# A change to a kernel

A Trainium2 kernel in Tile. Each change is traced through the code before it is run; then its result is given, and at the end why.

## The inputs

From the reference program:

~~~python
D_MODEL = 1024
BATCH = 1
SEQ = 256
DEPTH = 1
CHUNK = 64
EXPAND = 2
E_A = EXPAND * D_MODEL // 2
E_B = EXPAND * D_MODEL // 2
A_GROUPS = 8
A_BLOCK = 128
B_GROUPS = 8
CONV_WIDTH = 31
PLE_DIM = 256
NORM_EPS = 1e-6
LN_EPS = 1e-5
N_IN = 3 * E_A + 3 * E_B + 2 * D_MODEL
SPLIT_IDX = [E_A, 2 * E_A, 3 * E_A, 3 * E_A + E_B, 3 * E_A + 2 * E_B,
             3 * E_A + 3 * E_B, 3 * E_A + 3 * E_B + D_MODEL]
HEAD_DIM = 64
N_HEADS_A = 8
N_HEADS_B = 8
D_A = N_HEADS_A * HEAD_DIM
D_B = N_HEADS_B * HEAD_DIM
N_IDX_HEADS = 8
IDX_DIM = 64
D_RNN = 512
N_RNN_BLOCKS = 8
RNN_BLOCK = D_RNN // N_RNN_BLOCKS
CONV_WIDTH_2 = 4
LRU_C = 8.0
D_FF = 4 * D_MODEL
MOBA_BLOCK = 256
MOBA_TOPK = 3
DSA_MAX_TOPK = 256
Q_BLOCK = 128
N_BUCKETS = 32
MAX_DISTANCE = 128
N_BRANCHES = 3
N_ATTN_HEADS = N_HEADS_A + N_HEADS_B
EPS = 1e-6
NEG = -1e30
D_IN = sum(IN_SPLITS)
IN_OFFSETS = tuple(int(o) for o in np.cumsum(IN_SPLITS)[:-1])
_drawn_inputs = setup_inputs
def setup_inputs(seed=0):
    out = dict(first_inputs(seed))
    for name, value in second_inputs(seed + 1).items():
        if name != "x":
            out[name + "_2"] = value
    return out
def setup_inputs(seed=0):
    import zlib
    import numpy as np
    out = dict(_drawn_inputs(seed))
    spreads = {}
    factors = {'b_in': 3.315,
     'a_ln_g': 3.936,
     'a_ln_b': 6.404,
     'b_conv_b': 4.24,
     'b_gn_g': 3.392,
     'b_gn_b': 6.577,
     'ple_norm_g': 9.977,
     'b_r_2': 8.0,
     'b_i_2': 7.289,
     'a_bs': 2.895}
    for name, (base, spread) in spreads.items():
        noise = np.random.default_rng([zlib.crc32(name.encode()), seed]).standard_normal(out[name].shape)
        drawn = base * np.exp(spread * noise) if base else spread * noise
        out[name] = __import__('jax').numpy.asarray(drawn.astype(out[name].dtype))
    for name, factor in factors.items():
        out[name] = (out[name] * factor).astype(out[name].dtype)
    return out
~~~

## The kernel

This version passes the check below. Parts that the changes do not touch are left out, as marked.

~~~python
import math
from collections import deque
import numpy as np
import concourse.bass as bass
import concourse.tile as tile
from concourse import mybir
from concourse.masks import make_identity
from concourse._compat import with_exitstack
F32 = mybir.dt.float32
F32R = mybir.dt.float32r
AF = mybir.ActivationFunctionType
ALU = mybir.AluOpType
# ... lines 13 to 16 left out
S = 256
D = 1024
NEG = -1e30
GONE = -3e38
TAPS = 31
SCALAR_TAPS = 24
NF = 383
VEC = {}
_n = 0
for _name, _c in (
    ("norm_g", 8), ("lam", 4), ("b_in", 64), ("conv_w", TAPS * 8), ("conv_b", 8), ("gn_g", 8), ("gn_b", 8),
    ("ple_g", 8), ("final_g", 8), ("mix_g", 8), ("conv_w2", 16), ("conv_b2", 4), ("b_r", 4), ("b_i", 4),
    ("mlp_g", 8),
):
    VEC[_name] = _n
    _n += _c
NVEC = _n
NVEC0 = VEC["b_in"]
LOADS, SPLITS = 4, 4
AHEAD = 0.8
SLACK = 1.0
FIRST = 1.0
WARM = 9
HEAD = 'x0 x1 w0 x2 x3 s0 w1 x4 x5 x6 x7 w2 s1 w3'.split()
SPLIT2 = (0,)
LEAD = 2
FULL = ()
class Landed:
    def __init__(self):
        self.writes, self.reads, self.tags, self.before = {}, {}, {}, {}
    @staticmethod
    def span(ap):
        dims = [tuple(d) for d in ap.ap]
        lo = ap.offset % dims[0][0] if dims[0][0] > 0 else ap.offset
# ... lines 51 to 57 stand in the diff
        name = ap.tensor.name
        t = self.latest(self.reads.get(name, ()), *self.span(ap), unit)
        old = self.before.get(name)
        if old:
            t = max([t] + [self.latest(log.get(old, ()), 0, 1 << 30, unit) for log in (self.writes, self.reads)])
        return t
    def put(self, ap, t, unit):
        lo, hi = self.span(ap)
        w = self.writes.setdefault(ap.tensor.name, [])
        w[:] = [e for e in w if not (lo <= e[0] and e[1] <= hi)] + [(lo, hi, t, unit)]
    def read(self, ap, t, unit):
        lo, hi = self.span(ap)
        r = self.reads.setdefault(ap.tensor.name, [])
        r[:] = [e for e in r if not (lo <= e[0] and e[1] <= hi and e[3] is unit)] + [(lo, hi, t, unit)]
    def pool(self, pool, bufs):
        def tile(shape, dtype, tag, name, **k):
            t = pool.tile(shape, dtype, tag=tag, name=name, **k)
            old = self.tags.setdefault((id(pool), tag), [])
            n = k.get("bufs", bufs)
            if len(old) >= n:
                self.before[t.tensor.name] = old[-n]
            old.append(t.tensor.name)
# ... lines 80 to 87 stand in the diff
            aps = [v for v in (*a, *k.values()) if isinstance(v, bass.AP)]
            outs = [k["out"] if "out" in k else a[0]] + [v for n, v in k.items() if n == "accum_out"]
            begin = max([self.now] + [self.landed.at(v, self) for v in aps] + [self.landed.idle(o, self) for o in outs])
            self.now = begin + self.price(name, a, k, outs[0], aps)
            for v in aps:
                self.landed.read(v, self.now + 0.15, self)
            for o in outs:
                self.landed.put(o, self.now + self.lag, self)
            return op(*a, **k)
        return call
def _size(ap):
    n = 1
    for _, c in list(ap.ap)[1:]:
        n *= c
    return n
def _in_psum(ap):
    return ap.space == PSUM
def price_pe(name, a, k, out, aps):
    n = _size(out)
    if name == "transpose":
        return 0.107
    if a[2].dtype == F32R:
        return n / 2400 + 0.002
    return 4 * max(n, 128) / 2400
def price_dve(name, a, k, out, aps):
    n = max(_size(v) for v in aps)
    if name == "reciprocal":
        return 0.07 + n / 120
    if name in ("tensor_scalar", "tensor_copy"):
        two = not any(_in_psum(v) for v in aps)
        return 0.067 + n / (1920 if two else 960) + 0.06 * any(isinstance(v, bass.AP) for v in a[2:4])
# ... lines 119 to 129 left out
            t += 1.3
        return t
def price_pool(name, a, k, out, aps):
    if name == "memset":
        return 0.05 + _size(out) / 1150
    return 1.05 if name == "dma_start" else 0.3 + _size(out) * 0.165
def price_dma(name, a, k, out, aps):
    return 0.05 + _size(out) * 512 / 360e3
class Group:
    def __init__(self, w, nh, x, evac, cols=512, tok=False, pre=None, full=False):
        self.w, self.nh, self.x, self.evac = w, nh, x, evac
        self.cols, self.tok, self.pre, self.full = cols, tok, pre, full
        self.nk = 1024 // cols
class Chain:
    def __init__(self, rank, steps, after, ready):
        self.rank, self.steps, self.after, self.ready = rank, deque(steps), list(after), ready
        self.first = True
@with_exitstack
def tile_kernel(ctx, tc, xT, pT, vec, rows, ws, relx, onehot, wri, w_in, w_pa, w_pb, w_out,
                w_gate, w_ple, w_in2, w_kw, w_pa2, w_pb2, w_pc2, w_o, w_up, w_down, out):
    nc = tc.nc
    ctx.enter_context(tc.manual_schedule())
    cst = ctx.enter_context(tc.tile_pool(name="cst", bufs=1))
    raws = ctx.enter_context(tc.tile_pool(name="raws", bufs=4))
    wsp = ctx.enter_context(tc.tile_pool(name="wsp", bufs=5))
    act = ctx.enter_context(tc.tile_pool(name="act", bufs=23))
    tmp = ctx.enter_context(tc.tile_pool(name="tmp", bufs=4))
    psa = ctx.enter_context(tc.tile_pool(name="psa", bufs=4, space=PSUM))
    psx = ctx.enter_context(tc.tile_pool(name="psx", bufs=4, space=PSUM))
    scr = ctx.enter_context(tc.tile_pool(name="scr", bufs=1, space=DRAM))
    landed = Landed()
# ... lines 161 to 172 stand in the diff
        k = len(chains)
        while k and chains[k - 1].rank > rank:
            k -= 1
        chains.insert(k, c)
        return c
    def start_of(c):
        unit, _, slots = c.steps[0]
        for d in c.after:
            if d.steps:
                return None
            c.ready = max(c.ready, d.ready + (FIRST if unit is PE and c.first else 0.0))
        if any(free[k] < n for k, n in slots.items() if n > 0):
            return None
        return max(c.ready, unit.now)
    def poll(till=0.0):
        now = max(PE.now, till)
        k = 0
        while k < len(chains):
            c = chains[k]
            unit, fn, slots = c.steps[0]
            t = start_of(c)
            if t is not None and (t <= now if unit is PE else c.ready <= max(now, unit.now) and unit.now <= now + AHEAD):
                for s, n in slots.items():
                    free[s] -= max(n, 0)
                fn()
                for s, n in slots.items():
                    free[s] -= min(n, 0)
                c.steps.popleft()
                c.first = False
                c.ready = unit.now + unit.lag
                if c.steps and c.steps[0][0] is PE:
# ... lines 204 to 217 left out
    def finish(wanted):
        wanted = [c for c in wanted if c.steps]
        till = 0.0
        while wanted:
# ... lines 222 to 225 left out
            if wanted:
                times = [t for t in map(start_of, chains) if t is not None]
                assert times, "side work is stuck"
                till = max(PE.now, till + 0.05, min(times))
    class Operand:
        def __init__(self, name, n=2):
            self.H, self.L = ([h4(f"{name}{p}{j}", F32R) for j in range(n)] for p in "HL")
            self.made = {}
# ... lines 234 to 240 left out
        def split(self, c, n, src):
            return [(A, lambda: copy(self.high(c, n), src)), (V, lambda: sub_low(self.low(c, n), src, self.high(c, n)))]
        def split_scaled(self, c, src, g):
# ... lines 244 to 246 left out
            return [(A, lambda: copy(self.high(c), src, g)), (V, low)]
# ... lines 248 to 253 left out
    def h4(name, dt=F32):
        return act([P, 4, S], dt, tag="h4", name=name)
    def two(name, dt=F32):
        return [h4(f"{name}{j}", dt) for j in range(2)]
    def t2(name, tag="t2", bufs=3):
        return tmp([P, 512], F32, tag=tag, name=name, bufs=bufs)
    def t1(name):
        return tmp([P, S], F32, tag="t1", name=name, bufs=1)
# ... lines 262 to 264 left out
        return tmp([P, n], F32, tag=f"s{n}", name=name, bufs=6)
    def aux(name):
        return psx([P, 512], F32, tag="aux", name=name)
    def flat(t, i):
        return t[:, 2 * i:2 * i + 2].rearrange("p a b -> p (a b)")
    def copy(o, i, scale=1.0):
        A.activation(o, i, AF.Copy, scale=scale)
# ... lines 272 to 275 left out
    def add(o, a, b):
        V.tensor_tensor(o, a, b, ALU.add)
    def rsqrt_cols(o, ps, n, scale, eps):
        V.tensor_scalar(o, ps, scale, eps, op0=ALU.mult, op1=ALU.add)
# ... lines 280 to 283 left out
    def token_squares(src, sums, b, name, after, keep=None, ready=0.0):
        for m in range(2):
# ... lines 286 to 290 left out
            def square(m=m, st=st):
                if keep is not None:
                    copy(keep[m][:, b * 512:(b + 1) * 512], st["p"])
                A.activation(t2("tsq"), st["p"], AF.Square, accum_out=sums[:, m, b:b + 1])
# ... lines 295 to 297 left out
    E = {}
    raw, wh, wl, made, halves = {}, {}, {}, {}, []
    def load(i, parts=1):
        if i < len(halves):
# ... lines 302 to 304 left out
            for k in range(parts):
                SYNC.dma_start(raw[i][:, k * n:(k + 1) * n], g.w[hb, :, k * n:(k + 1) * n])
    def split(i, parts=1):
        if i < len(halves) and not halves[i][0].full:
# ... lines 309 to 313 left out
            for k in range(parts):
                a, h, lo = (t[:, k * n:(k + 1) * n] for t in (r, wh[i], wl[i]))
                made[i].append(side([(A, lambda h=h, a=a: copy(h, a)), (V, lambda lo=lo, a=a, h=h: sub_low(lo, a, h))],
                                    rank=SPLIT, ready=landed.at(a, A)))
# ... lines 318 to 328 left out
    def col(name, c):
        return vt[:, VEC[name] + c:VEC[name] + c + 1]
    rowt = {}
    def row(name, i, a=0, n=D):
        if name not in rowt:
            rowt[name] = h4(name).rearrange("p a b -> p (a b)")
        SYNC.dma_start(rowt[name][:, a:a + n],
# ... lines 336 to 343 left out
    def scaled(name, gain, c, op, after=(), rank=EVAC, ready=0.0):
        op.put(c, 1, side(op.split_scaled(c, chunk(c), gain(c)), after, rank, ready))
    def spread_rows(name, r, n, after, rank=SOON, keep=True):
        st = {}
# ... lines 348 to 350 left out
        def s3():
            E[name] = t2(name, "rows", 1)
            copy(E[name][:, :n * S], st["p"][:, :n * S])
        return side([(PE, s2, {"aux": 1})] + ([(A, s3, {"aux": -1})] if keep else []), after, rank)
    def normed(name, gain, rows, after, rank=SOON, lead=0, slots={}):
# ... lines 356 to 367 left out
    def head():
        xg = E["xg"] = Operand("xg")
        st = {"p": aux("x0")}
        for _ in range(WARM):
            PE.matmul(st["p"][:, P:S], ones, ones, start=True, stop=True)
        SYNC.dma_start(x[0][:, 0:2], xT[0][:, 0:2])
        SYNC.dma_start(vt[:, :NVEC0], vec[:, :NVEC0])
        load(0, 2)
        SYNC.dma_start(x[0][:, 2:4], xT[0][:, 2:4])
        load(1)
        SYNC.dma_start(x[1], xT[1])
# ... lines 379 to 381 left out
        SYNC.dma_start(vt[:, NVEC0:], vec[:, NVEC0:])
# ... lines 383 to 394 left out
        def square(m):
            A.activation(t2("tsq"), st[m], AF.Square, accum_out=cols[:, m:m + 1])
# ... lines 397 to 399 left out
        free["aux"] -= 1
        for item in HEAD:
            kind, k = item[0], int(item[1])
            if kind == "x":
                scaled("xg", lambda c: col("norm_g", c), k, xg, rank=SPLIT, ready=landed.at(chunk(k), A))
            elif kind == "w":
                split(k, 2 if k in SPLIT2 else 1)
            elif k == 0:
                s0 = side([(A, lambda: A.activation(sq, x[0], AF.Square)), (V, lambda: halve(512)),
                           (V, lambda: halve(256)), (PE, total)], (), SPLIT, landed.at(x[0], A))
                turns = [side([(PE, lambda m=m: turn(m), {"aux": 1})], (), SPLIT, landed.at(x[1], PE))
# ... lines 411 to 420 left out
        E["xn"] = normed("xn", lambda c: col("norm_g", c), lambda: E["R1"][:, :S], [R1], URGENT,
# ... lines 422 to 426 left out
    def evac_v(hf):
        def f(ps, m):
# ... lines 429 to 454 left out
            if hf == 1 and m == 1:
                E["ws"] = h4("wst").rearrange("p a (b c) -> p (a b) c", b=2)
                SYNC.dma_start(E["ws"], ws)
                G.memset(E["ws"][64:128, :, 0:64], 0.0)
                row("abs", 3)
            return ev
        return f
    XN = lambda: E["xn"]
    plan.append(Group(w_in[0], 4, lambda: E["xg"], evac_v(0), tok=True))
    cv = []
    gn_done = [None] * 4
    def evac_ab(j):
        def f(ps, i):
            if i == 0:
                if j == 0:
                    cv.extend(two("cv"))
                return None
            sg = t2("sg").rearrange("p (a b) -> p a b", a=2)
            h, c0 = hpad[j // 2], 2 * (j % 2)
            acc = cv[j // 2][:, c0:c0 + 2]
            def gate(e):
                A.activation(sg[:, e], ps[1][:, e * S:(e + 1) * S], AF.Sigmoid, bias=col("b_in", 16 + 2 * j + e))
            def enter(e):
                V.scalar_tensor_tensor(h[:, c0 + e, 30:286], ps[0][:, e * S:(e + 1) * S],
                                       col("b_in", 8 + 2 * j + e), sg[:, e], op0=ALU.add, op1=ALU.mult)
            def first_tap(e):
                c = 2 * j + e
                A.activation(acc[:, e], h[:, c0 + e, 0:S], AF.Identity, bias=col("conv_b", c),
                             scale=col("conv_w", c))
            def tap(e, k):
                V.scalar_tensor_tensor(acc[:, e], h[:, c0 + e, k:k + S], col("conv_w", 8 * k + 2 * j + e),
                                       acc[:, e], op0=ALU.mult, op1=ALU.add)
            ev = side([(A, lambda: gate(0)), (A, lambda: gate(1)), (V, lambda: enter(0)), (V, lambda: enter(1))],
                      (), EVAC, PE.now + PE.lag)
# ... lines 489 to 505 stand in the diff
        st = {}
        a = acc.rearrange("p a b -> p (a b)")
        def s1():
            st["p"] = aux(f"gn{j}")
# ... lines 510 to 516 stand in the diff
            st["s"] = aux(f"gs{j}")
            for i in range(4):
                PE.matmul(st["s"][:, i:i + 1], st["q"][:, i * P:(i + 1) * P], ones[:, 0:1], start=True, stop=True)
        def s4():
            st["r"] = small("gnr", 4)
            V.tensor_scalar(st["r"], st["s"][:, :4], 1.0 / P, 1e-5, op0=ALU.mult, op1=ALU.add)
        def s4b():
            G.tensor_tensor(st["r"], st["r"], negh, ALU.pow)
        def s6():
            st["b"] = aux(f"gb{j}")
            spread(st["b"], st["r"], 4)
        def s7():
            mul(a, a, st["b"])
        return [(PE, s1, {"aux": 1, "gn": 1}), (A, s2, {"aux": -1}), (PE, s3, {"aux": 1}), (V, s4, {"aux": -1}),
                (G, s4b), (PE, s6, {"aux": 1}), (V, s7, {"aux": -1, "gn": -1})]
    for j in range(4):
        plan.append(Group(w_in[2 + j], 4, XN, evac_ab(j)))
    plan.append(Group(w_in[1], 4, XN, evac_v(1), tok=True))
    def evac_act(key, func, bcol, then=None):
        def mk(j):
            def f(ps, i):
                if i == 0:
                    E[key, j] = h4(f"{key}{j}")
                def act_(e):
                    A.activation(E[key, j][:, 2 * i + e], ps[i][:, e * S:(e + 1) * S], func,
                                 bias=col("b_in", bcol + 4 * j + 2 * i + e))
                ev = side([(A, lambda: act_(0)), (A, lambda: act_(1))], (), EVAC, PE.now + PE.lag)
                if then:
                    then(2 * j + i, ev)
                return ev
            return f
        return mk
    def gated(q, ev):
        j, k = divmod(2 * q, 4)
        st = {}
        u, z = E["u", j][:, k:k + 2], E["za", j][:, k:k + 2]
        def s1():
            st["p"] = aux(f"mx{q}")
            for i in range(2):
                for m in range(2):
                    PE.matmul(st["p"][:, i * S + m * P:i * S + (m + 1) * P],
# ... lines 558 to 568 left out
    def branch_b(q, ev):
# ... lines 570 to 572 left out
        def silu(e):
            A.activation(h[:, k + e], h[:, k + e], AF.Silu, bias=col("gn_b", 2 * q + e), scale=col("gn_g", 2 * q + e))
        if q == 0:
            E["yb"] = Operand("yb")
        E["yb"].put(2 * q, 2, side([(A, lambda: silu(0)), (A, lambda: silu(1)),
                                    (V, lambda: mul(h2, h2, E["zb", j][:, k:k + 2]))] + E["yb"].split(2 * q, 2, h2),
                                   [ev, gn_done[q]]))
# ... lines 580 to 583 left out
    ):
        ev_ = evac_act(key, func, bcol, then)
        for j in range(2):
            plan.append(Group(w_in[first + j], 4, XN, ev_(j), full=first + j in FULL))
        first += 2
    def evac_pa(j):
        def f(ps, i):
            if i == 0:
                E["mg", j] = h4(f"mg{j}")
            return side([(V, lambda: mul(flat(E["mg", j], i), ps[i], flat(E["sga", j], i)))], (), EVAC,
                        PE.now + PE.lag)
        return f
    def pre_pa():
        t = h4("pt")
        SYNC.dma_start(t[:, :2], pT)
        E["p"] = Operand("p", 1)
        E["p"].put(0, 2, side(E["p"].split(0, 2, t[:, :2]), (), SOON, landed.at(t[:, :2], A)))
        prep_bias()
    for j in range(2):
        plan.append(Group(w_pa[j], 4, lambda: E["ya"], evac_pa(j), pre=None if j else pre_pa))
    def evac_ple(j):
        def f(ps, i):
            if i == 0:
                E["px", j] = h4(f"px{j}")
            return side([(A, lambda: copy(flat(E["px", j], i), ps[i]))], (), EVAC, PE.now + PE.lag)
        return f
    for j in range(2):
        plan.append(Group(w_ple[j], 1, lambda: E["p"], evac_ple(j)))
    def merge(op, ps, i, j, t, gate):
# ... lines 613 to 616 left out
        ch = side(steps, (), EVAC, PE.now + PE.lag)
# ... lines 618 to 620 left out
    def evac_pb(j):
        def f(ps, i):
            if i == 0 and j == 0:
                E["m"] = Operand("m")
            return merge(E["m"], ps, i, j, flat(E["mg", j], i), flat(E["sgb", j], i))
        return f
    for j in range(2):
        plan.append(Group(w_pb[j], 4, lambda: E["yb"], evac_pb(j)))
    def residual(key, gain, ps, j, i, steps, keep=None, then=None):
# ... lines 630 to 633 left out
        ev = side(steps + [(V, lambda: add(flat(x[j], i), ps[i], flat(x[j], i)))], (), EVAC, PE.now + PE.lag)
        E[key, "a"].append(ev)
# ... lines 636 to 647 left out
    def evac_out(j):
        def f(ps, i):
            ev = residual("x1", lambda c: col("ple_g", c), ps, j, i, [])
            if j == 1 and i == 1:
                c = side([(V, lambda: mean_squares("x1", r2c)), (G, root(r2c, 2))], E["x1", "c"], SOON)
                E["R2c"] = spread_rows("R2", r2c, 1, [c])
            return ev
        return f
    for j in range(2):
        plan.append(Group(w_out[j], 4, lambda: E["m"], evac_out(j)))
    fgm = cst.tile([P, 8], F32, name="fgm")
    rr = cst.tile([P, 4], F32, name="rr")
    r3 = cst.tile([P, 2], F32, name="r3")
    def evac_gate(j):
        def f(ps, i):
            c0 = 4 * j + 2 * i
            if c0 == 0:
                mul(fgm, vt[:, VEC["final_g"]:VEC["final_g"] + 8], vt[:, VEC["mix_g"]:VEC["mix_g"] + 8])
                E["x2"] = Operand("x2")
                E["sqb"] = h4("sqb")
                E["x2", "s"] = small("x2", 4).rearrange("p (a b) -> p a b", a=2)
                E["x2", "c"], E["x2", "a"], E["x2", "q"] = [], [], []
            t = t2("gt", "gt", 2)
            t3 = t.rearrange("p (a b) -> p a b", a=2)
            xx = flat(x[j], i)
            def norm():
                mul(t3, ps[i].rearrange("p (a b) -> p a b", a=2), E["R2"][:, None, :S].to_broadcast([P, 2, S]))
            ev = side([(V, norm), (A, lambda: A.activation(t, t, AF.Sigmoid)),
                       (V, lambda: mul(t, t, flat(E["px", j], i))), (V, lambda: add(xx, xx, t))],
                      [E["R2c"]], EVAC, PE.now + PE.lag)
            for e in range(2):
# ... lines 679 to 685 stand in the diff
            def total():
                if c0:
                    add(flat(E["sqb"], 0), flat(E["sqb"], 0), st["q"])
            E["x2", "q"].append(side([(A, square, {"pr": 1}), (V, total, {"pr": -1})], [ev] + E["x2", "q"], SOON))
            E["x2", "a"].append(ev)
            if i == 1:
                E["x2", "c"] += token_squares(x, E["x2", "s"], j, "x2", E["x2", "a"][-2:])
            if i == 1 and j == 1:
                norm_in2()
            return ev
        return f
    for j in range(2):
        plan.append(Group(w_gate[j], 4, lambda: E["x1"], evac_gate(j)))
    def norm_in2():
        st = {}
        sqb = E["sqb"]
        def s2():
            st["p"] = aux("ss3")
            for m in range(2):
                PE.matmul(st["p"][:, m:m + 1], sqb[:, 2, m * P:(m + 1) * P], ones[:, 0:1], start=True, stop=True)
        def s3():
            mul(r3, rr[:, 0:2], rr[:, 0:2])
            mul(r3, r3, st["p"][:, 0:2])
            V.tensor_scalar(r3, r3, 1.0 / D, 1e-6, op0=ALU.mult, op1=ALU.add)
        def keep(c):
            V.scalar_tensor_tensor(chunk(c), chunk(c), col("final_g", c), E["R3"][:, :S], op0=ALU.mult, op1=ALU.mult)
        a = side([(V, lambda: add(sqb[:, 2], sqb[:, 0], sqb[:, 1])), (PE, s2, {"aux": 1})], E["x2", "q"], SOON)
        b = side([(V, lambda: mean_squares("x2", rr[:, 0:2])), (G, root(rr[:, 0:2], 2))], E["x2", "c"], SOON)
        E["rho"] = side([(V, s3, {"aux": -1}), (G, root(r3, 2)), (V, lambda: mul(rr[:, 2:4], r3, rr[:, 0:2]))],
                        [a, b], SOON)
        R3 = spread_rows("R3", rr, 2, [E["rho"]])
        E["xn2"] = normed("xn2", lambda c: fgm[:, c:c + 1], lambda: E["R3"][:, S:], [R3])
        E["x3"] = side([(V, lambda c=c: keep(c)) for c in range(8)], list(E["xn2"].made.values()))
    def prep_bias():
        st = {}
# ... lines 721 to 727 left out
        def s2():
            fs = t2("fs")
            copy(fs[:16, :384], st["p"][:16, :384])
            E["bsc"] = scr.tile([16, P, NF], F32, name="bsc")
            nc.gpsimd.dma_start(E["bsc"], fs[:16, None, :NF].to_broadcast([16, P, NF]))
        E["fs"] = side([(PE, s1, {"aux": 1}), (A, s2, {"aux": -1})], ready=PE.now + 8)
    def load_bias():
        sc = E["bsc"]
        for b in range(4):
            E["bias", b] = h4(f"bias{b}")
            nc.gpsimd.dma_start(E["bias", b], bass.AP(tensor=sc.tensor, offset=sc.offset + 4 * b * P * NF + 127,
                                                      ap=[[NF - 1, P], [P * NF, 4], [1, S]]))
# ... lines 740 to 774 left out
    def evac_val(b):
        def f(ps, m):
# ... lines 777 to 783 left out
            return side([(A, lambda: copy(t[:, m * 512:(m + 1) * 512], ps[m], rr[:, 2 + m:3 + m]))], [E["rho"]], EVAC,
                        PE.now + PE.lag)
        return f
    for b in range(2):
        plan.append(Group(w_in2[b], 4, lambda: E["x2"], evac_val(b), tok=True))
    XN2 = lambda: E["xn2"]
    def evac_xc(ps, i):
# ... lines 791 to 795 left out
        t, acc = E["xcp"], E["xcv"]
        def begin(c):
            A.activation(acc[:, c], t[:, c, 0:S], AF.Identity, bias=col("conv_b2", c), scale=col("conv_w2", c))
        def tap(c, k):
            V.scalar_tensor_tensor(acc[:, c], t[:, c, k:k + S], col("conv_w2", 4 * k + c), acc[:, c],
                                   op0=ALU.mult, op1=ALU.add)
        ev = side([(A, lambda: copy(t[:, 2 * i:2 * i + 2, 3:259], ps[i].rearrange("p (a b) -> p a b", a=2)))], (),
                  EVAC, PE.now + PE.lag)
        for c in (2 * i, 2 * i + 1):
            E["xcc"].append(side([(A, lambda c=c: begin(c))] + [(V, lambda c=c, k=k: tap(c, k)) for k in range(1, 4)],
                                 [ev]))
        return ev
    def evac_yc(ps, i):
# ... lines 809 to 811 left out
        ev = side([(A, lambda: A.activation(flat(E["gy"], i), ps[i], AF.Gelu_apprx_tanh))], (), EVAC,
                  PE.now + PE.lag)
        if i == 1:
# ... lines 815 to 817 left out
            for c in range(4):
                st = {}
                def s1(c=c, st=st):
                    st["p"] = aux(f"lru{c}")
                    for t in range(2):
                        PE.matmul(st["p"][:, t * S:(t + 1) * S], wrd[:, t, c], E["xcv"][:, c], start=True, stop=True)
                def s2(c=c, st=st):
                    A.activation(E["gr"][:, c], st["p"][:, :S], AF.Sigmoid, bias=col("b_r", c))
                    A.activation(E["gi"][:, c], st["p"][:, S:], AF.Sigmoid, bias=col("b_i", c))
                gates.append(side([(PE, s1, {"aux": 1}), (A, s2, {"aux": -1})], [ev, E["xcc"][c]]))
# ... lines 828 to 830 left out
            def roots(i):
                A.activation(flat(E["sqt"], i), flat(E["ta"], i), AF.Sqrt)
# ... lines 833 to 837 left out
    def lru(c):
# ... lines 839 to 841 left out
        q, e = w[:, c, 0:S], E["xcv"][:, c]
# ... lines 843 to 852 left out
    plan.append(Group(w_in2[2], 4, XN2, evac_xc))
    plan.append(Group(w_in2[3], 4, XN2, evac_yc))
    def evac_keep(key, then=None):
        def f(ps, i):
# ... lines 857 to 860 left out
            ev = side([(A, lambda: copy(flat(t, i), ps[i]))], (), EVAC, PE.now + PE.lag)
            E[key, "c"].append(ev)
            if i == 1 and then:
                then()
            return ev
        return f
    wi = cst.tile([P, 2, 8], F32, name="wi")
    kk = cst.tile([P, S], F32, name="kk")
    sel = cst.tile([P, 384], F32, name="sel")
    sc = cst.tile([P, 384], F32, name="sc")
    spans = ((0, 0, P), (1, P, 384))
    def half(h):
        return slice(64 * (h % 2), 64 * (h % 2) + 64)
    def qk(ps, q, k, h):
        PE.matmul(ps[:, 0:P], q[half(h), h // 2, 0:P], k[:, 0:P], start=True, stop=True)
        PE.matmul(ps[:, P:384], q[half(h), h // 2, P:S], k, start=True, stop=True)
    def evac_kw(ps, i):
        p = ps[0]
        wt = t1("wiT")
        V.memset(sc, 0.0)
        st = {}
        def turn():
            st["p"] = aux("wi")
            for m in range(2):
                PE.transpose(st["p"][:, m * 8:(m + 1) * 8], wt[64:72, m * P:(m + 1) * P], ident[64:72, 64:72])
        ev = side([(A, lambda: copy(wt[64:72], p[64:72, :S])), (A, lambda: copy(kk[0:64], p[0:64, :S])),
                   (A, lambda: copy(kk[64:128], p[0:64, :S]))], (), EVAC, PE.now + PE.lag)
        w = side([(PE, turn, {"aux": 1}),
                  (A, lambda: copy(wi.rearrange("p a b -> p (a b)"), st["p"][:, :16]), {"aux": -1})], [ev])
        heads = []
        for h in range(8):
            sh = {}
            def s1(h=h, sh=sh):
# ... lines 894 to 900 stand in the diff
                                       op0=ALU.mult, op1=ALU.add)
            heads.append(side([(PE, s1, {"aux": 1}), (A, s2, {"aux": -1, "ix": 1}),
                               (V, lambda h=h, sh=sh: s3(h, sh, *spans[0])),
                               (V, lambda h=h, sh=sh: s3(h, sh, *spans[1]), {"ix": -1})], [w] + E["qi", "c"]))
        def causal():
            V.scalar_tensor_tensor(sc, sc, 8.0 ** -0.5 * 64.0 ** -0.5, cneg, op0=ALU.mult, op1=ALU.add)
        def best(a, b):
            m8 = small("m8", 8)
            V.max(m8, sc[:, a:b])
            V.match_replace(sc[:, a:b], m8, sc[:, a:b], GONE)
        def mask():
            V.tensor_scalar(sel, sc, -2e38, NEG, op0=ALU.is_gt, op1=ALU.mult)
        E["sel"] = side([(V, causal)] + [(V, lambda a=a, b=b: best(a, b)) for _ in range(8) for _, a, b in spans]
                        + [(V, mask)], heads)
        return ev
    plan.append(Group(w_in2[4], 4, XN2, evac_keep("qi")))
    plan.append(Group(w_kw, 1, XN2, evac_kw, cols=128))
    def attend(br, hb):
        st = {}
        q, k, v = E[f"q{br}"], E[f"k{br}"], va[br]
        y = E["y", br]
        def s1():
            st["p"] = []
            for i in range(2):
                h = 2 * hb + i
                ps = aux(f"s{br}{hb}{i}")
                qk(ps, q, k[half(h), h // 2], h)
                st["p"].append(ps)
            st["s"] = tmp([P, 2, 384], F32, tag="sm", name="sm", bufs=2)
        def s2(i):
            h = 8 * br + 2 * hb + i
            b = E["bias", h // 4][:, h % 4]
            V.scalar_tensor_tensor(st["s"][:, i, 0:P], st["p"][i][:, 0:P], 0.125, b[:, P:S], op0=ALU.mult,
                                   op1=ALU.add)
            V.scalar_tensor_tensor(st["s"][:, i, P:384], st["p"][i][:, P:384], 0.125, b, op0=ALU.mult,
                                   op1=ALU.add)
        def s2b():
            add(st["s"], st["s"], sel[:, None, :].to_broadcast([P, 2, 384]))
        def s3():
            mx = small("mx", 6)
            V.tensor_reduce(mx, st["s"].rearrange("p a (b c) -> p (a b) c", b=3), AXX, ALU.max)
            m3 = mx.rearrange("p (a b) -> p a b", a=2)
            V.tensor_tensor(m3[:, :, 1], m3[:, :, 1], m3[:, :, 2], ALU.max)
            st["m"] = small("nm", 4)
            V.tensor_scalar(st["m"].rearrange("p (a b) -> p a b", a=2), m3[:, :, 0:2], -1.0, None, op0=ALU.mult)
        def s4(i):
            if i == 0:
                st["l"] = small("l", 4)
            for m, a, b in spans:
                c = slice(2 * i + m, 2 * i + m + 1)
                A.activation(st["s"][:, i, a:b], st["s"][:, i, a:b], AF.Exp, bias=st["m"][:, c],
                             accum_out=st["l"][:, c])
        def s5():
            V.reciprocal(st["l"], st["l"])
            for i in range(2):
                for m, a, b in spans:
                    V.tensor_scalar(st["s"][:, i, a:b], st["s"][:, i, a:b], st["l"][:, 2 * i + m:2 * i + m + 1],
                                    None, op0=ALU.mult)
        def s6():
            st["q"] = []
            for i in range(2):
                ps = aux(f"pt{br}{hb}{i}")
                for b in range(3):
                    PE.transpose(ps[:, b * P:(b + 1) * P], st["s"][:, i, b * P:(b + 1) * P], ident)
# ... lines 965 to 971 stand in the diff
            st["y"] = aux(f"y{br}{hb}")
            for i in range(2):
                h = 2 * hb + i
                o = st["y"][64 * i:64 * i + 64]
                PE.matmul(o[:, 0:S], v[:, h * 64:(h + 1) * 64], st["t"][i][:, 0:S], start=True, stop=False,
                          skip_group_check=True)
                PE.matmul(o[:, P:S], v[:, 512 + h * 64:512 + (h + 1) * 64], st["t"][i][:, S:384], start=False,
                          stop=True, skip_group_check=True)
        return [(PE, s1, {"aux": 2, "sm": 1}), (V, lambda: s2(0), {"aux": -1}), (V, lambda: s2(1), {"aux": -1})] + (
            [(V, s2b)] if br else []) + [
            (V, s3), (A, lambda: s4(0)), (A, lambda: s4(1)), (V, s5), (PE, s6, {"aux": 2, "sm": -1}),
            (A, lambda: s7(0), {"aux": -1, "pt": 1}), (A, lambda: s7(1), {"aux": -1, "pt": 1}),
            (PE, s8, {"aux": 1, "pt": -2}), (A, lambda: copy(y.high(hb), st["y"][:, :S])),
            (V, lambda: sub_low(y.low(hb), st["y"][:, :S], y.high(hb)), {"aux": -1})]
    def attention(br):
        def f():
            E["y", br] = Operand(f"y{br}", 1)
            for hb in range(4):
                E["y", br].put(hb, 1, side(attend(br, hb), [E["lru"]] + E[f"q{br}", "c"] + E[f"k{br}", "c"]
                                           + ([E["sel"]] if br else [])))
        return f
    for br in range(2):
        plan.append(Group(w_in2[5 + 2 * br], 4, XN2, evac_keep(f"q{br}")))
        plan.append(Group(w_in2[6 + 2 * br], 4, XN2, evac_keep(f"k{br}", attention(br))))
    for i in range(6):
        plan.append(Group(w_in2[9 + i], 4, XN2, evac_keep(f"g{i}")))
    def pre_merge():
        prev = list(E["y", 0].made.values()) + list(E["y", 1].made.values())
        for i in (4, 5, 0, 1, 2, 3):
            t = E[f"g{i}"]
            prev = [side([(A, lambda t=t: A.activation(t, t, AF.Sigmoid))], prev + E[f"g{i}", "c"], SOON)]
            E[f"g{i}", "c"] = prev
    def evac_pc(j):
        def f(ps, i):
# ... lines 1006 to 1008 left out
            return side([(V, lambda: mul(flat(E["m2", j], i), ps[i], flat(g, i)))], E[f"g{4 + j}", "c"], EVAC,
                        PE.now + PE.lag)
        return f
    def evac_p2(br, j):
        def f(ps, i):
# ... lines 1014 to 1016 left out
            return merge(E["m2"] if br else None, ps, i, j, flat(E["m2", j], i), flat(E[f"g{2 * br + j}"], i))
        return f
    for j in range(2):
        plan.append(Group(w_pc2[j], 2, lambda: E["yc"], evac_pc(j), pre=pre_merge if j == 0 else None))
    for br, w in ((0, w_pa2), (1, w_pb2)):
        for j in range(2):
            plan.append(Group(w[j], 2, lambda br=br: E["y", br], evac_p2(br, j)))
    r4 = cst.tile([P, 2], F32, name="r4")
    def evac_o(j):
        def f(ps, i):
            if j == 0 and i == 0:
                finish([E["x3"]])
                E["xt"] = [h4(f"xt{m}").rearrange("p a b -> p (a b)") for m in range(2)]
                row("fin", 4)
            ev = residual("x4", lambda c: col("mlp_g", c), ps, j, i, [], E["xt"])
# ... lines 1032 to 1035 left out
    for j in range(2):
        plan.append(Group(w_o[j], 4, lambda: E["m2"], evac_o(j)))
    def evac_up(n):
        def f(ps, i):
            if n == 0 and i == 0:
                E["h"] = Operand("h", 8)
            op, c, t = E["h"], 4 * n + 2 * i, t2("rl", "gt", 2)
            t3 = t.rearrange("p (a b) -> p a b", a=2)
            ch = side([(A, lambda: A.activation(t, ps[i], AF.Relu)),
                       (A, lambda: A.activation(op.high(c, 2), t3, AF.Square)), (V, lambda: mul(t, t, t)),
                       (V, lambda: sub_low(op.low(c, 2), t3, op.high(c, 2)))], (), EVAC, PE.now + PE.lag)
            op.put(c, 2, ch)
            return ch
        return f
    for n in range(8):
        plan.append(Group(w_up[n], 4, lambda: E["x4"], evac_up(n)))
    ss = cst.tile([P, 2, 2], F32, name="ss")
    def evac_down(cg):
        def f(ps, m):
            finish([E["r4"]])
            sl = slice(cg * 512, (cg + 1) * 512)
            xt, xa = E["xt"][m][:, sl], E["xt"][m][:, 0:512]
            def close():
                add(r, ss[:, m, 0:1], ss[:, m, 1:2])
                V.tensor_scalar(r, r, 1.0 / D, 1e-6, op0=ALU.mult, op1=ALU.add)
            def early():
                copy(xa, xa, r)
                nc.scalar.dma_start(out[m * P:(m + 1) * P, 0:512], xa)
            def late():
                V.tensor_scalar(y, y, r, None, op0=ALU.mult)
                nc.sync.dma_start(out[m * P:(m + 1) * P, 512:1024], y)
# ... lines 1067 to 1073 stand in the diff
                c = side([(V, close), (G, root(r, 1))], [sq], SPLIT)
                side([(A, early)], [c], SPLIT)
                side([(V, late)], [c, gain], SPLIT)
            return ev
        return f
    for cg in range(2):
        plan.append(Group(w_down[cg], 16, lambda: E["h"], evac_down(cg), tok=True))
    halves += [(g, hb) for g in plan for hb in range(g.nh)]
    head()
    banks = X = None
    readers = [[], []]
    for i, (g, hb) in enumerate(halves):
        if hb == 0:
            if g.pre:
                g.pre()
            X = g.x()
            finish(readers.pop(0))
            readers.append([])
            banks = [psa([P, 512], F32, tag="acc", name=f"acc{i}_{b}") for b in range(2 if g.cols > P else 1)]
        if g.full:
            W = raw.pop(i).rearrange("p (k c) -> p k c", k=g.nk)
        else:
            H = wh.pop(i).rearrange("p (k c) -> p k c", k=g.nk)
            L = wl.pop(i).rearrange("p (k c) -> p k c", k=g.nk)
            parts = made.pop(i)
        last = hb == g.nh - 1
        for n in range(2 if g.tok else g.cols // P):
            o = banks[n] if g.tok else banks[n // 2][:, (n % 2) * S:(n % 2 + 1) * S]
            ns = slice(n * P, (n + 1) * P)
            opens = hb == 0 and (g.tok or n % 2 == 0)
            for k in range(g.nk):
# ... lines 1105 to 1114 left out
            if last and (g.tok or n % 2 == 1 or g.cols == P):
                ev = g.evac(banks, n if g.tok else n // 2)
                if ev:
                    readers[-1].append(ev)
# ... lines 1119 to 1124 left out
def _bucket(d):
    n = np.maximum(d, 0)
    nf = np.maximum(n, 1).astype(np.float32)
    large = 16 + (np.log(nf / np.float32(16)) / np.float32(math.log(8.0)) * np.float32(16)).astype(np.int32)
# ... lines 1129 to 1137 left out
def layout(a):
# ... lines 1139 to 1141 left out
    u, v, za, ab, ag, zb, ga, gb = (part(w, i) for i in range(8))
    abg = []
    for j in range(4):
        abg += [ab[:, j * 256:(j + 1) * 256], ag[:, j * 256:(j + 1) * 256]]
# ... lines 1146 to 1149 left out
    d["xT"] = np.ascontiguousarray(xx.T.reshape(2, 4, P, S).transpose(0, 2, 1, 3))
    pp = np.asarray(a["p"])[0, 0]
    d["pT"] = np.ascontiguousarray(pp.T.reshape(2, P, S).transpose(1, 0, 2))
    vecs = {
        "norm_g": a["norm_g"], "b_in": border, "conv_w": a["b_conv_w"], "conv_b": a["b_conv_b"],
# ... lines 1155 to 1177 left out
    w2 = np.asarray(a["w_in_2"])[0]
    o = np.cumsum([0, 512, 512, 512, 512, 512, 512, 512, 64, 8, 512, 512, 3072])
    qa, ka, va, qb, kb, vb, qi, ki, wi, xc, yc, gates = (w2[:, o[i]:o[i + 1]] for i in range(12))
# ... lines 1181 to 1191 left out
def kernel(**inputs):
# ... lines 1193 to 1198 left out
    for name in ORDER:
# ... lines 1200 to 1202 left out
        args.append(t.ap())
    out = nc.dram_tensor("out_0_dram", (S, D), F32, kind="ExternalOutput").ap()
# ... lines 1205 to 1207 left out
    return np.asarray(r.results[0]["out_0_dram"]).reshape(1, S, D)
~~~

## The check

Each version is built for the chip and then run in the instruction-level simulator with its race detector on. The run must end, and the outputs must be finite and agree with the reference within bounds. A version can fail by a data race, a semaphore race, a deadlock, NaN or inf, wrong values, a read of memory that it has not written, or a refusal by the build. The simulator fills memory that was never written with NaN and refuses most reads of bytes that still belong to an earlier tile. Tile gives a tile its slot at its first write; tiles of one tag take their slots in the order in which the code first writes them, while other ready work may be reordered; a deadlock over slots is found when the kernel is built.

## Change 1, to the kernel above

~~~diff
--- before.py
+++ after.py
@@ -51,7 +51,7 @@
         return lo, lo + sum(s * (c - 1) for s, c in dims[1:]) + 1
     @staticmethod
     def latest(log, lo, hi, unit):
-        return max((unit.now if u is unit else t for a, b, t, u in log if a < hi and lo < b), default=0.0)
+        return max((t - unit.back if u is unit else t for a, b, t, u in log if a < hi and lo < b), default=0.0)
     def at(self, ap, unit):
         return self.latest(self.writes.get(ap.tensor.name, ()), *self.span(ap), unit)
     def idle(self, ap, unit):
@@ -80,8 +80,8 @@
             return t
         return tile
 class Unit:
-    def __init__(self, eng, price, landed, lag=0.25):
-        self.eng, self.price, self.landed, self.lag, self.now = eng, price, landed, lag, 0.0
+    def __init__(self, eng, price, landed, lag=0.25, back=0.25):
+        self.eng, self.price, self.landed, self.lag, self.back, self.now = eng, price, landed, lag, back, 0.0
     def __getattr__(self, name):
         op = getattr(self.eng, name)
         def call(*a, **k):
@@ -161,12 +161,12 @@
     act, tmp, raws, wsp, psa, psx = (landed.pool(p, n) for p, n in
                                      ((act, 23), (tmp, 4), (raws, 4), (wsp, 5), (psa, 4), (psx, 4)))
     A = Unit(nc.scalar, ScalarPrice(), landed)
-    V = Unit(nc.vector, price_dve, landed)
+    V = Unit(nc.vector, price_dve, landed, back=0.12)
     PE = Unit(nc.tensor, price_pe, landed)
     G = Unit(nc.gpsimd, price_pool, landed)
-    SYNC = Unit(nc.sync, price_dma, landed, lag=2.0)
+    SYNC = Unit(nc.sync, price_dma, landed, lag=2.0, back=2.0)
     chains = []
-    free = {"aux": 4, "sm": 2, "pt": 4, "ix": 3, "pr": 3, "gn": 2}
+    free = {"aux": 4, "sm": 2, "pt": 4, "ix": 3, "pr": 3, "gn": 2, "cva": 2}
     URGENT, SPLIT, EVAC, SOON, SIDE = range(5)
     def side(steps, after=(), rank=SIDE, ready=0.0):
         c = Chain(rank, [(*s, {})[:3] for s in steps], after, ready)
@@ -489,17 +489,25 @@
             begun = side([(A, lambda: first_tap(0)), (A, lambda: first_tap(1))], [ev])
             taps = [side([(V, lambda e=e, k=k: tap(e, k)) for k in range(1, TAPS - SCALAR_TAPS)
                           for e in range(2)], [begun])]
-            for k in range(TAPS - SCALAR_TAPS, TAPS):
+            both = {"a": acc.rearrange("p a b -> p (a b)")}
+            def weigh(t, k):
+                for e in range(2):
+                    copy(t[:, e * S:(e + 1) * S], h[:, c0 + e, k:k + S], col("conv_w", 8 * k + 2 * j + e))
+            def begin2():
+                both["b"] = t2("cva", "cva", 2)
+                weigh(both["b"], TAPS - SCALAR_TAPS)
+            begun2 = side([(A, begin2, {"cva": 1})], [begun])
+            for k in range(TAPS - SCALAR_TAPS + 1, TAPS):
                 st = {}
-                def weigh(k=k, st=st):
-                    st["t"] = t2("pr", "w2", 7)
-                    for e in range(2):
-                        copy(st["t"][:, e * S:(e + 1) * S], h[:, c0 + e, k:k + S], col("conv_w", 8 * k + 2 * j + e))
-                def gather(st=st):
-                    a = acc.rearrange("p a b -> p (a b)")
-                    add(a, a, st["t"])
-                taps.append(side([(A, weigh, {"pr": 1}), (V, gather, {"pr": -1})], [begun]))
-            gn_done[j] = side(group_norm(j, acc), taps + [g for g in gn_done[:j]])
+                which = "ab"[k % 2]
+                def product(k=k, st=st):
+                    st["t"] = t2("pr", "w2", 5)
+                    weigh(st["t"], k)
+                def gather(st=st, which=which):
+                    add(both[which], both[which], st["t"])
+                taps.append(side([(A, product, {"pr": 1}), (V, gather, {"pr": -1})], [begun2]))
+            joined = side([(V, lambda: add(both["a"], both["a"], both["b"]), {"cva": -1})], taps)
+            gn_done[j] = side(group_norm(j, acc), [joined] + gn_done[:j])
             return ev
         return f
     def group_norm(j, acc):
@@ -510,7 +518,7 @@
             for i in range(2):
                 PE.matmul(st["p"][:, i * S:(i + 1) * S], cen, acc[:, i], start=True, stop=True)
         def s2():
-            st["q"] = t2("gnq", "w2", 7)
+            st["q"] = t2("gnq", "w2", 5)
             A.activation(st["q"], st["p"], AF.Square)
             copy(a, st["p"])
         def s3():
@@ -679,7 +687,7 @@
                 scaled("x2", lambda c: fgm[:, c:c + 1], c0 + e, E["x2"], [ev])
             st = {}
             def square():
-                st["q"] = t2("sqb", "w2", 7) if c0 else flat(E["sqb"], 0)
+                st["q"] = t2("sqb", "w2", 5) if c0 else flat(E["sqb"], 0)
                 for e in range(2):
                     A.activation(st["q"][:, e * S:(e + 1) * S], chunk(c0 + e), AF.Square,
                                  scale=col("final_g", c0 + e))
@@ -894,7 +902,7 @@
                 sh["p"] = aux(f"ix{h}")
                 qk(sh["p"], E["qi"], kk[half(h)], h)
             def s2(sh=sh):
-                sh["t"] = t2("ix", "w2", 7)
+                sh["t"] = t2("ix", "w2", 5)
                 A.activation(sh["t"][:, :384], sh["p"][:, :384], AF.Relu)
             def s3(h, sh, m, a, b):
                 V.scalar_tensor_tensor(sc[:, a:b], sh["t"][:, a:b], wi[:, m, h:h + 1], sc[:, a:b],
@@ -965,7 +973,7 @@
                 st["q"].append(ps)
             st["t"] = []
         def s7(i):
-            t = t2("pt", "w2", 7)
+            t = t2("pt", "w2", 5)
             copy(t[:, :384], st["q"][i][:, :384])
             st["t"].append(t)
         def s8():
@@ -1067,7 +1075,7 @@
             ev = side([(V, lambda: V.scalar_tensor_tensor(xt, ps[m], r4[:, m:m + 1], xt, op0=ALU.mult, op1=ALU.add))],
                       (), EVAC, PE.now + PE.lag)
             sq = side([(A, lambda: A.activation(t2("sqd"), xt, AF.Square, accum_out=ss[:, m, cg:cg + 1]))], [ev], EVAC)
-            y = t2("y", "w2", 7) if cg else xt
+            y = t2("y", "w2", 5) if cg else xt
             gain = side([(V, lambda: mul(y, xt, rowt["fin"][:, sl]))], [ev] if cg else [sq], EVAC)
             if cg:
                 r = small("rf", 1)
~~~

### Trace

1. Hunks in diff order.
 - `Landed.latest`: for an entry made by the asking unit, returns `t - unit.back` in place of `unit.now`.
 - `Unit.__init__`: gains `back=0.25`.
 - Units: V gets `back=0.12`, SYNC gets `back=2.0`. `free` gains `"cva": 2`.
 - `evac_ab`: a second convolution accumulator `both["b"]` in new tag `cva` (2 buffers of [P, 512] F32), `begin2`, `product`, `gather` and a `joined` chain.
 - Tag `w2` goes from 7 to 5 buffers in `pr`, `gnq`, `sqb`, `ix`, `pt` and `y`.

2. Timing model. `self.eng, self.price, self.landed, self.lag, self.back, self.now = eng, price, landed, lag, back, 0.0` sets `back` on the instance, so `__getattr__` is not reached for it. `put` stores `self.now + self.lag`. For A the result is the end of its own writer; for V it is 0.13 after it; for a read entry on A it is 0.1 before its end. `begin = max([self.now] + ...)` absorbs any smaller value, and no semaphore or operand derives from these numbers. Only the emission order of side steps moves. Tile still records each access as it is traced, so dependencies follow whatever order comes out. Order matters where a slot is taken, which steps 5 to 7 take up.

3. Are all 31 taps still summed, each once? TAPS − SCALAR_TAPS = 7.
 - `first_tap` covers 0, and the V `tap` loop runs `range(1, 7)`, 1 to 6.
 - `begin2` calls `weigh(both["b"], 7)`, writing both 256-column halves by A.
 - The loop `range(8, 31)` covers 8 to 30: k = 8 goes to "a", k = 9 to "b", k = 19 to "b", k = 30 to "a".
 - That is 1 + 6 + 1 + 23 = 31, and `joined` adds b into a once.

 `gather(st=st, which=which)` and `product(k=k, st=st)` bind per trip. `weigh`, `both`, `h`, `c0` and `acc` are locals of one call of `f`, so another j does not rebind them. The sum is complete; only its rounding order changes.

4. Who writes `both["b"]` before it is read? Each product chain is built with `[begun2]`, and `start_of` returns None while `d.steps` is non-empty. `begin2` therefore runs, and creates and fills the tile, before any `gather` looks up the name. The V read after A write is a cross-engine dependency that Tile guards. For "a", V taps and gathers are all read-modify-writes of `acc` after `begun`; Tile adds their waits. `joined` waits on all `taps`, which include the V tap chain and all 23 product chains. `group_norm` waits on `[joined] + gn_done[:j]`. Nothing reads a partial sum.

5. Can `cva` stall? j = 0 and j = 1 take the two counts at `begin2`. For j = 2, `any(free[k] < n ...)` holds it back until a `joined` returns one with `{"cva": -1}`. By then the add that last reads the old tile has been emitted on V, so the third tile's slot wait points at earlier work. `joined` for j = 0 needs its taps; those need `pr`, and `pr` is returned by `gather`, which needs only V. Products of j = 2 cannot hold `pr` without `begun2` of j = 2. No loop of counters exists. Python leaves `both["b"]` bound after the join, but nothing uses it again.

6. Does `w2` at 5 hold the convolution phase? The counters allow `pr` 3 and `gn` 2. `gnq` is allocated at `s2` and last read at `s3`, both inside the span in which `gn` is held (`s1` to `s7`). By the counters the peak is at most 3 + 2 = 5 tiles, exactly the buffers. A sixth first write cannot be emitted before one last reader is. Could a long-lived `gnq` block a rotating slot? It lives only from an A square to the next PE step of its chain. A product is two 256-wide activations of roughly 0.4 µs each. Five newer tiles would have to pass inside that window, and A's emission is limited by `unit.now <= now + AHEAD` with AHEAD 0.8. That is unlikely, and the Tile allocator is described as drawing from a free pool.

7. Other `w2` users, phase by phase.
 - `sqb` uses `pr` (3). It follows gate, whose operand x1 comes from m and `yb`; each `yb` part waits for `gn_done[q]`. So the convolution tiles are finished: peak at most 3 by the counter.
 - `ix` (3) starts after `w`, whose matmuls use `xn2`, which hangs on R3, `rho`, and `E["x2", "q"]`. All sqb work precedes it: peak 3.
 - `pt` (4) with `ix` (3) would be 7, above 5. Is that overlap reachable? Branch 1 waits for `E["sel"]`, whose `after` is `heads`, so no overlap there. Branch 0 waits only for `E["lru"]`, q0 and k0. No counter excludes the overlap.

8. Following that open point by timing. The head chains are created in `evac_kw`, before the groups for q0 and k0, and `side` puts equal ranks in creation order, so the heads are scanned before attention. Each of those groups has 8 k-steps over 4 column blocks of 256; in the split form with about three products each that is near 10 µs, so about 20 µs pass before `attend` may begin. Eight heads need about 0.65 µs of PE, 0.5 µs of A and 0.6 µs of V each. If the per-channel LRU work holds V longer, attention's V steps are held as well, and afterwards V meets the ready head steps before attention's. A first `pt` also needs QK, bias adds, max, four exps, scaling and six transposes. Four `pt` tiles beside two or more `ix` tiles would need heads still unfinished after all that. Parts of `poll` and `lru` are left out, so this closes on the printed ordering and estimates, not on a counter.

9. `y`: two tiles, for cg = 1 and m = 0, 1, created after all attention feeding `y0` and `y1`. Peak 2, below 5.

10. Space and legality. `w2` gives back 2 × 2 KiB per partition and `cva` takes 2 × 2 KiB: net zero. `weigh` is an ACTIVATE Copy with a per-partition scale, which the Trainium skill allows as a pointer operand. The new add has two F32 SBUF inputs over the same 128 partitions, both starting at partition 0, so the Vector engine's warning about two SBUF inputs in different quadrants is not met. No PSUM bank is newly shared: aux stays at 4.

11. Neighbours on A and V: one V add per j replaces one gather (23 + 1 against 24), and A's 24 weighings remain. Lifetimes of `cv` are hardly longer, so pressure on the 23 `h4` buffers should stay close to what it was, although emission order shifts.

12. Weighing. No certain fault appeared. The riskiest new access is the use of five `w2` slots, closed in the convolution by `"pr": 3` and `"gn": 2`, and in attention by chain order and the long q0/k0 groups. The next is `both["b"]`, closed by `[begun2]` and `joined`. The remaining risk is a slot deadlock from `pt` beside `ix`, or from shifted order. The forecast is a pass.

Verdict before the run: it passes the check (chance of passing: 87 in 100).

### Result

The version passed the check.

## Why change 1 passed

A near version deadlocked:

~~~text
DeadlockException: Deadlock detected!
Tile cva_1133 (needed by I-1134, InstActivation from kernel.py::96) is waiting for a slot of tag 'cva' (without tag= or offset=, a tile's tag is its name) of pool 'tmp' (bufs=2); all of that tag's slots are held by cva_501, cva_702.
Tile raw34_1301 (needed by I-1302, InstDMACopy from kernel.py::96) is waiting for a slot of tag 'raw' of pool 'raws' (bufs=4); all of that tag's slots are held by raw30_1136, raw31_1174, raw32_1212, raw33_1257.
If the tiles on a line above must be live at the same time, raise bufs= for their tag or give some of them another tag.
  line 1213, in kernel: with tile.TileContext(nc) as tc:
~~~

From that version to this one:

~~~diff
--- before.py
+++ after.py
@@ -167,5 +167,5 @@
     SYNC = Unit(nc.sync, price_dma, landed, lag=2.0, back=2.0)
     chains = []
-    free = {"aux": 4, "sm": 2, "pt": 4, "ix": 3, "pr": 3, "gn": 2}
+    free = {"aux": 4, "sm": 2, "pt": 4, "ix": 3, "pr": 3, "gn": 2, "cva": 2}
     URGENT, SPLIT, EVAC, SOON, SIDE = range(5)
     def side(steps, after=(), rank=SIDE, ready=0.0):
@@ -497,5 +497,5 @@
                 both["b"] = t2("cva", "cva", 2)
                 weigh(both["b"], TAPS - SCALAR_TAPS)
-            begun2 = side([(A, begin2)], [begun])
+            begun2 = side([(A, begin2, {"cva": 1})], [begun])
             for k in range(TAPS - SCALAR_TAPS + 1, TAPS):
                 st = {}
@@ -507,5 +507,5 @@
                     add(both[which], both[which], st["t"])
                 taps.append(side([(A, product, {"pr": 1}), (V, gather, {"pr": -1})], [begun2]))
-            joined = side([(V, lambda: add(both["a"], both["a"], both["b"]))], taps)
+            joined = side([(V, lambda: add(both["a"], both["a"], both["b"]), {"cva": -1})], taps)
             gn_done[j] = side(group_norm(j, acc), [joined] + gn_done[:j])
             return ev
~~~

The easiest place to break is the two-slot tag in `both["b"] = t2("cva", "cva", 2)`. Each `cva` tile lives from `begin2` until the add in `joined`, while four convolution groups each ask for one.

The lines `"cva": 2`, `{"cva": 1}` on `begin2` and `{"cva": -1}` on `joined` keep it right. `start_of` returns None while `free[k] < n`, so a third `begin2` is emitted only after an earlier `joined` has emitted its last reader on V.

The near version differs only by lacking those three. Its message shows `cva_1133` waiting, in an `InstActivation`, for slots held by `cva_501` and `cva_702`. Likely the third `begin2` stood on A ahead of products that an earlier `joined` needs: `tc.manual_schedule()` keeps A's instructions in the written order, so those products, the gathers and the join never come. The second line, `raw34_1301` waiting on four raw tiles, is likely the same stall, since `split` reads raw tiles with an A copy. The deciding rule, that a tile waits for a slot held by live tiles, comes from the message.

Tap coverage holds too: 0, 1 to 6, 7, and 8 to 30 make 31. In the convolution the smaller `w2` is covered by `pr` 3 plus `gn` 2, which equals 5; for `pt` 4 beside `ix` 3 no printed counter keeps the sum at 5.

On a chip. No chip run of this version is shown, and a pass in the simulator leaves that open.

The trace in hindsight. The forecast was right. Step 5 decided it: it found that `any(free[k] < n ...)` holds j = 2 until a `joined` returns a count, which is what the near version lacked. Recounted: 23 products plus `begin2` make 24 scalar taps; `w2` gives up 2 × 2 KiB and `cva` takes 2 × 2 KiB; 8 × 4 × 3 matmuls at about 0.109 µs give 10.4 µs.

Step 12 ranked `w2` above `cva`. Step 6's "That is unlikely" and step 8's timing are estimates, and step 8 also rests on left-out parts of `poll` and `lru`. The pass settles that no `w2` deadlock arises in this build; it does not show how many `pt` and `ix` tiles overlap.

To carry over. When a change adds a rotating tile that lives across several scheduled chains, check that its first write cannot be emitted ahead of the last reader that frees its slot, for example by a counter equal to its buffer count, taken at the first write and returned only with the last reader. Otherwise a blocked first write on an engine kept in the written order by `manual_schedule` can stand ahead of the work that would free its slot.
